# A change to a kernel

A Trainium2 kernel in Tile. Each change is traced through the code before it is run; then its result is given, and at the end why.

## The inputs

From the reference program:

~~~python
D_MODEL = 1024
BATCH = 1
SEQ = 256
DEPTH = 2
CTX_LEN = 256
GRID_W = 64
HEAD_DIM = 64
N_MOD = 9
D_FF = 2816
EPS = 1e-6
NEG_INF = -1e30
NA_HEADS = 4
NA_WIN_H_MAX = 8
NA_WIN_W = 16
NA_QCB = 16
NA_KCB = 32
NA_WIDTH = NA_HEADS * HEAD_DIM
POOL_WINDOWS = (2, 4, 8, 16)
POOL_GROUPS = 4
POOL_WIDTH = 256
POOL_GC = POOL_WIDTH // POOL_GROUPS
GQA_Q_HEADS = 8
GQA_KV_HEADS = 2
GQA_GROUP = GQA_Q_HEADS // GQA_KV_HEADS
GQA_QB = 128
GQA_Q_WIDTH = GQA_Q_HEADS * HEAD_DIM
GQA_KV_WIDTH = GQA_KV_HEADS * HEAD_DIM
ROPE_THETA = 10000.0
OFF_A_Q = 0
OFF_A_K = OFF_A_Q + NA_WIDTH
OFF_A_V = OFF_A_K + NA_WIDTH
OFF_B_U = OFF_A_V + NA_WIDTH
OFF_C_Q = OFF_B_U + POOL_WIDTH
OFF_C_K = OFF_C_Q + GQA_Q_WIDTH
OFF_C_V = OFF_C_K + GQA_KV_WIDTH
D_IN = OFF_C_V + GQA_KV_WIDTH
D_MIX = NA_WIDTH + POOL_WIDTH + GQA_Q_WIDTH
kernel_name = 'hybrid_na_pool_gqa_macaron_dit'
_drawn_inputs = setup_inputs
def setup_inputs(seed: int = 0) -> dict:
    key = jax.random.key(seed)
    ks = jax.random.split(key, 20)
    nrm = jax.random.normal
    f32 = jnp.float32
    return {
        'x': nrm(ks[0], (BATCH, SEQ, D_MODEL), f32),
        'c': nrm(ks[1], (BATCH, D_MODEL), f32),
        'ctx': nrm(ks[2], (BATCH, CTX_LEN, D_MODEL), f32),
        'c_ctx': nrm(ks[3], (D_MODEL,), f32),
        'w_ada': nrm(ks[4], (DEPTH, D_MODEL, N_MOD * D_MODEL), f32) * D_MODEL ** -0.5,
        'b_ada': nrm(ks[5], (DEPTH, N_MOD * D_MODEL), f32) * 0.02,
        'norm_g': 1.0 + 0.05 * nrm(ks[6], (DEPTH, 3, D_MODEL), f32),
        'ffn1_up': nrm(ks[7], (DEPTH, D_MODEL, 2 * D_FF), f32) * D_MODEL ** -0.5,
        'ffn1_down': nrm(ks[8], (DEPTH, D_FF, D_MODEL), f32) * D_FF ** -0.5,
        'ffn2_up': nrm(ks[9], (DEPTH, D_MODEL, 2 * D_FF), f32) * D_MODEL ** -0.5,
        'ffn2_down': nrm(ks[10], (DEPTH, D_FF, D_MODEL), f32) * D_FF ** -0.5,
        'w_in': nrm(ks[11], (DEPTH, D_MODEL, D_IN), f32) * D_MODEL ** -0.5,
        'w_out': nrm(ks[12], (DEPTH, D_MIX, D_MODEL), f32) * D_MIX ** -0.5,
        'na_rpb': nrm(ks[13], (DEPTH, NA_HEADS, 2 * NA_WIN_H_MAX - 1, 2 * NA_WIN_W - 1), f32) * 0.1,
        'pool_w': nrm(ks[14], (DEPTH, POOL_GROUPS, POOL_GC, POOL_GC), f32) * POOL_GC ** -0.5,
        'pool_scale': 1.0 + 0.1 * nrm(ks[15], (DEPTH, POOL_WIDTH), f32),
        'q_norm_g': 1.0 + 0.05 * nrm(ks[16], (DEPTH, HEAD_DIM), f32),
        'k_norm_g': 1.0 + 0.05 * nrm(ks[17], (DEPTH, HEAD_DIM), f32),
        'final_g': 1.0 + 0.05 * nrm(ks[18], (D_MODEL,), f32),
    }
def setup_inputs(seed=0):
    import zlib
    import numpy as np
    out = dict(_drawn_inputs(seed))
    spreads = {}
    factors = {'na_rpb': 8.0, 'q_norm_g': 8.0, 'k_norm_g': 8.0}
    for name, (base, spread) in spreads.items():
        noise = np.random.default_rng([zlib.crc32(name.encode()), seed]).standard_normal(out[name].shape)
        drawn = base * np.exp(spread * noise) if base else spread * noise
        out[name] = __import__('jax').numpy.asarray(drawn.astype(out[name].dtype))
    for name, factor in factors.items():
        out[name] = (out[name] * factor).astype(out[name].dtype)
    return out
~~~

## The kernel

This version passes the check below. Parts that the changes do not touch are left out, as marked.

~~~python
from contextlib import ExitStack
import numpy as np
import concourse.bass as bass
import concourse.tile as tile
from concourse import mybir
from concourse._compat import with_exitstack
F32 = mybir.dt.float32
F32R = mybir.dt.float32r
I32 = mybir.dt.int32
AF = mybir.ActivationFunctionType
ALU = mybir.AluOpType
AX = mybir.AxisListType
D = 1024
KD = 8
TX = 256
NT = 512
DFF = 2816
NEG = -1.0e30
EPS = 1e-6
RSQRT_MAGIC = 1597463007.0 - 4194304.0
FPARTS = [(0, 8), (8, 6), (14, 8)]
RAW_BUFS = 3
NA_LOOK = 5
GQA_LOOK = 3
LOOKS = (((0, 6),), ((0, 6),))
ADAQ = lambda nc: nc.sync
ADA_AHEAD = 2
ADA_RATE = 1.3
ADA_TOT = 22.0
T2K = 12
W_BUFS = 7
@with_exitstack
def dit_kernel(
    ctx: ExitStack,
    tc: tile.TileContext,
    x, c, ctx_in, c_ctx, w_ada, b_ada, norm_g,
    ffn1_up, ffn1_down, ffn2_up, ffn2_down, w_in, w_out,
    na_rpb, pool_w, pool_scale, q_norm_g, k_norm_g, final_g,
    k_ident, k_rot, k_rope, k_mask, k_pool, k_edge,
    out,
):
    nc = tc.nc
    PSUM = bass.MemoryType.PSUM
    const = ctx.enter_context(tc.tile_pool(name="const", bufs=1))
    rawp = ctx.enter_context(tc.tile_pool(name="rawp", bufs=RAW_BUFS))
    wp = ctx.enter_context(tc.tile_pool(name="wp", bufs=W_BUFS))
    actp = ctx.enter_context(tc.tile_pool(name="actp", bufs=2))
    tmp = ctx.enter_context(tc.tile_pool(name="tmp", bufs=3))
    small = ctx.enter_context(tc.tile_pool(name="small", bufs=3))
    dramp = ctx.enter_context(tc.tile_pool(name="dramp", bufs=1, space=bass.MemoryType.DRAM))
    ps_mm = ctx.enter_context(tc.tile_pool(name="ps_mm", bufs=5, space=PSUM))
    ps_aux = ctx.enter_context(tc.tile_pool(name="ps_aux", bufs=2, space=PSUM))
    ps_ada = ctx.enter_context(tc.tile_pool(name="ps_ada", bufs=1, space=PSUM))
    PE, ACT, DVE, POOL, SP = nc.tensor, nc.scalar, nc.vector, nc.gpsimd, nc.sync
    hT = const.tile([128, KD, NT], F32, name="hT")
    ident = const.tile([128, 128], F32, name="ident")
    rot = const.tile([128, 128], F32, name="rot")
    rope = const.tile([128, 2, TX], F32, name="rope")
    mask = const.tile([128, 64], mybir.dt.uint32, name="mask")
    ones = const.tile([128, 1], F32, name="ones")
    hind = const.tile([128, 2], F32, name="hind")
    colsA = const.tile([128, 112], F32, name="colsA")
    colsB = const.tile([128, 112], F32, name="colsB")
    sc = const.tile([128, KD, 32], F32, name="sc")
    modT = const.tile([128, 144, 2], F32, name="modT")
    gsc = const.tile([128, 6, KD, 2], F32, name="gsc")
    hgt = const.tile([128, 4, KD, 2], F32, name="hgt")
    bm = const.tile([128, 2048], F32, name="bm")
    edge = const.tile([128, 2, 4, 8], F32, name="edge")
    pwbd = const.tile([128, 2, 128], F32, name="pwbd")
    def mm_bank(dt=F32):
        return ps_mm.tile([128, 512], dt, tag="mm", name="mm")
    def aux_bank():
        return ps_aux.tile([128, 512], F32, tag="aux", name="aux")
    pending = []
    clock = [0.0]
    def later(us, fn):
        pending.append([clock[0] + us, fn])
    def tick(us):
        clock[0] += us
        while True:
            ready = [p for p in pending if p[0] <= clock[0]]
            if not ready:
                return
            p = min(ready, key=lambda q: q[0])
            pending.remove(p)
            p[1]()
    def flush():
        while pending:
            p = min(pending, key=lambda q: q[0])
            pending.remove(p)
            p[1]()
    stream = []
    st = {"load": 0, "raws": 0, "split": 0, "out": 0}
    slots = {}
    def add_main(src3, shape, splits):
        stream.append(("main", src3, shape, splits))
    def add_ada(g, k):
        stream.append(("ada", g, k))
    extra = []
    borrowed = set()
    def emit_load():
# ... lines 103 to 106 left out
        else:
            st["raws"] += 1
            raw = rawp.tile([128, 2048], F32, tag="raw", name="raw")
# ... lines 110 to 130 left out
    def loads():
        while raw_wants and st["raws"] < RAW_BUFS:
            st["raws"] += 1
            raw_wants.pop(0)()
        while st["load"] < len(stream) and (st["raws"] < RAW_BUFS or stream[st["load"]][0] == "main" and extra):
            emit_load()
    ada_ps = {}
    def ada_quantum(g, k, raw):
        if k == 0:
            ada_ps[g] = ps_ada.tile([128, 512], F32, tag="ada", name="ada")
        ps = ada_ps[g]
        for j in range(4):
            PE.matmul(out=ps[32 * j:32 * j + 32, :], lhsT=sc[:, k, :], rhs=raw[:, j * 512:(j + 1) * 512], start=(k == 0), stop=(k == KD - 1))
        st["raws"] -= 1
        loads()
        if k == KD - 1:
            sb = ada_rows(ada_ps.pop(g))
            later(5.0, lambda: ada_columns(sb, [2 * g, 2 * g + 1], 2))
    ada_load, ada_todo = [], []
    def ada_step():
        st["due"] = st.get("due", 0) + (2 if not ada_todo or ada_todo[0][0] == 2 else ADA_RATE)
        while st["due"] >= 1:
            st["due"] -= 1
            ada_one()
    def ada_one():
        while ada_load and len(ada_todo) < ADA_AHEAD + 1:
            m, h, k = ada_load.pop(0)
            raw = tmp.tile([128, 512], F32, tag="t2k", bufs=T2K, name="ada_raw")
            ADAQ(nc).dma_start(out=raw, in_=w_ada[m // 9, k * 128:(k + 1) * 128, m % 9 * D + h * 512:m % 9 * D + (h + 1) * 512])
            ada_todo.append((m, h, k, raw))
        if not ada_todo or len(ada_todo) <= ADA_AHEAD and ada_load:
            return
        m, h, k, raw = ada_todo.pop(0)
        if h + k == 0:
            st["out"] += 1
            ada_ps["acc"] = wp.tile([128, 2, D], F32, tag="w", name="ada_acc")
        acc = ada_ps["acc"]
        for s in range(2):
            o, col = acc[:, s, h * 512:(h + 1) * 512], sc[:, k, s:s + 1]
            if k == 0:
                ACT.activation(out=o, in_=raw, func=AF.Copy, scale=col)
            else:
                DVE.scalar_tensor_tensor(out=o, in0=raw, scalar=col, in1=o, op0=ALU.mult, op1=ALU.add)
        if h == 1 and k == KD - 1:
            later(5.0 if m == 2 else ADA_TOT, lambda: ada_total(m, acc))
    def ada_total(m, acc):
        ps = ps_ada.tile([128, 512], F32, tag="ada", name="ada")
        for j in range(4):
            PE.matmul(out=ps[32 * j:32 * j + 32, :].rearrange("p (s f) -> p s f", s=2), lhsT=ones.to_broadcast([128, 32]),
                      rhs=acc[:, :, j * 256:(j + 1) * 256], start=True, stop=True)
        st["out"] -= 1
        tick(0.86)
        sb = ada_rows(ps)
        later(5.0, lambda: ada_columns(sb, [m], 1))
        pump()
    def ada_rows(ps):
        sb = tmp.tile([128, 512], F32, tag="t2k", bufs=T2K, name="adasb")
        ACT.copy(out=sb, in_=ps)
        return sb
    def ada_columns(sb, ms, n):
        tp = aux_bank()
        sel = ident.rearrange("p (j w) -> p j w", j=4)[:, :, 0:n]
        for q in range(4):
            PE.matmul(out=tp[:, q * 4 * n:(q + 1) * 4 * n].rearrange("p (j s) -> p j s", j=4), lhsT=sb[:, q * 128:(q + 1) * 128], rhs=sel, start=True, stop=True)
        for i, m in enumerate(ms):
            l, mod = divmod(m, 9)
            sl = modT[:, l * 72 + mod * 8:l * 72 + mod * 8 + 8, :]
            if n == 1:
                v, o = tp[:, 0:16].rearrange("p (s q j) -> p j q s", s=2, q=2), sl.rearrange("p (j q) s -> p j q s", j=4)
            else:
                v, o = tp[:, 0:32].rearrange("p (q j s) -> p j q s", q=4, j=4)[:, 2 * i:2 * i + 2], sl.rearrange("p (j q) s -> p j q s", j=2)
            bsrc = (colsB if l else colsA)[:, mod * 8:mod * 8 + 8].rearrange("p (j q) -> p j q", j=o.shape[1])
            DVE.tensor_tensor(out=o, in0=v, in1=bsrc[:, :, :, None].to_broadcast(list(o.shape)), op=ALU.add)
            derived(l, mod)
    def derived(l, mod):
        sl = modT[:, l * 72 + mod * 8:l * 72 + mod * 8 + 8, :]
        i = mod // 3
        if mod % 3 == 1:
            o = 72 + i * 8
            DVE.scalar_tensor_tensor(
                out=gsc[:, l * 3 + i], in0=sl, scalar=1.0,
                in1=(colsB if l else colsA)[:, o:o + 8, None].to_broadcast([128, 8, 2]), op0=ALU.add, op1=ALU.mult)
        elif mod in (2, 8):
            DVE.tensor_scalar(out=hgt[:, l * 2 + (mod == 8)], in0=sl, scalar1=0.5, scalar2=None, op0=ALU.mult)
    def next_main(force=False):
        while (force or not st.get("hold")) and st["split"] < len(stream) and stream[st["split"]][0] == "ada" and ("raw", st["split"]) in slots:
            _, g, k = stream[st["split"]]
            raw = slots.pop(("raw", st["split"]))
            st["split"] += 1
            later(0.0, lambda g=g, k=k, raw=raw: ada_quantum(g, k, raw))
        return ("raw", st["split"]) in slots and stream[st["split"]][0] == "main"
    def run_ada():
        i = st["split"]
        if i < len(stream) and stream[i][0] == "ada" and st.get("sub", 0) == 0 and ("raw", i) in slots:
            _, g, k = stream[i]
            st["split"] += 1
            ada_quantum(g, k, slots.pop(("raw", i)))
            tick(0.93)
            return True
        return False
    def emit_split(between=None):
        if not next_main(True):
            tick(0.0)
            assert next_main(True)
        i, j = st["split"], st.get("sub", 0)
        _, src, shape, splits = stream[i]
        raw = slots[("raw", i)]
# ... lines 238 to 241 left out
        w = wp.tile([128, 2, 1024], F32R, tag="w", name="w")
# ... lines 243 to 252 left out
        if j == len(splits):
            slots.pop(("raw", i))
            if i not in borrowed:
                st["raws"] -= 1
            i, j = i + 1, 0
# ... lines 258 to 262 left out
    def pump():
        while st["out"] < st["look"] and next_main():
            emit_split()
    def take():
        while st["nslot"] <= st["take"]:
            emit_split()
        s = slots.pop(("w", st["take"]))
        st["take"] += 1
        return s
    def done(n=1):
        st["out"] -= n
        pump()
    MM = {512: 0.2138, 256: 0.1079}
    def mm3(ps, pairs, n, start, stop):
        last = len(pairs) - 1
        for i, ((wh, wl), (ah, al)) in enumerate(pairs):
            PE.matmul(out=ps, lhsT=wh, rhs=ah, start=start and i == 0, stop=False)
            PE.matmul(out=ps, lhsT=wh, rhs=al, start=False, stop=False)
            PE.matmul(out=ps, lhsT=wl, rhs=ah, start=False, stop=stop and i == last)
            tick(3 * MM[n])
    def wcol(slot, k, j):
        return slot[0][:, k, j * 128:(j + 1) * 128], slot[1][:, k, j * 128:(j + 1) * 128]
    def acol(a, k, lo, hi):
        return a[:, 0, k, lo:hi], a[:, 1, k, lo:hi]
    accs = {}
    adds = []
    def acc_chunk(vs, k):
        lo, hi = vs[0] * TX, vs[-1] * TX + TX
        if k == 0:
            if 0 in vs:
                accs["sum"] = tmp.tile([128, NT], F32, tag="acc", bufs=1, name="acc")
# ... lines 294 to 297 left out
        sq = tmp.tile([128, NT], F32, tag="t2k", bufs=T2K, name="sq")[:, 0:hi - lo]
# ... lines 299 to 302 left out
        else:
            acc = accs["sum"]
            adds.append(lambda: DVE.tensor_tensor(out=acc[:, lo:hi], in0=acc[:, lo:hi], in1=sq, op=ALU.add))
            later(0.9, lambda: adds and adds.pop(0)())
    def rsqrt(ps, n, scale):
        vv = small.tile([128, 40], F32, tag="rs_v", name="rs_v")[:, 0:n]
        y = small.tile([128, 40], F32, tag="rs_y", name="rs_y")[:, 0:n]
        t = small.tile([128, 40], F32, tag="rs_t", name="rs_t")[:, 0:n]
        DVE.tensor_scalar(out=vv, in0=ps, scalar1=0.5 * scale, scalar2=0.5 * EPS, op0=ALU.mult, op1=ALU.add)
        DVE.tensor_scalar(out=y.bitcast(I32), in0=vv.bitcast(I32), scalar1=-0.5, scalar2=RSQRT_MAGIC, op0=ALU.mult, op1=ALU.add)
        for _ in range(3):
# ... lines 314 to 316 left out
            else:
                DVE.tensor_tensor(out=t, in0=y, in1=y, op=ALU.mult)
                DVE.tensor_tensor(out=t, in0=t, in1=vv, op=ALU.mult)
            DVE.scalar_tensor_tensor(out=y, in0=t, scalar=1.5, in1=y, op0=ALU.subtract, op1=ALU.mult, reverse0=True)
        return y
    rstds = {}
    def stat(v):
        while adds:
            adds.pop(0)()
        ps = aux_bank()
        terms = accs[v]
        for tb in range(2):
            for i, s in enumerate(terms):
                PE.matmul(out=ps[:, tb:tb + 1], lhsT=s[:, tb * 128:(tb + 1) * 128], rhs=ones, start=(i == 0), stop=(i == len(terms) - 1))
        rstds[v] = rsqrt(ps[:, 0:2], 2, 1.0 / D)
    def spread(v):
        rb = aux_bank()
        for tb in range(2):
            PE.matmul(out=rb[:, tb * 128:(tb + 1) * 128], lhsT=rstds[v][:, tb:tb + 1].to_broadcast([128, 128]), rhs=ident, start=True, stop=True)
        return rb
    def apply(v, i, a, pace=0.0, rb=None):
        rb = rb or spread(v)
        cols = slice(v * TX, v * TX + TX)
        l, n = divmod(i, 3)
        ts = {}
        def low(k):
            ah, al = acol(a, k, v * TX, v * TX + TX)
            sh = modT[:, l * 72 + 3 * n * 8 + k, v:v + 1]
            if k not in ts:
                return
            DVE.scalar_tensor_tensor(out=al, in0=ts.pop(k), scalar=sh, in1=ah.bitcast(F32), op0=ALU.add, op1=ALU.subtract)
        def step(k):
            if k < KD:
                t = ts[k] = tmp.tile([128, TX], F32, tag="nt", bufs=3, name="nt")
                DVE.scalar_tensor_tensor(out=t, in0=hT[:, k, cols], scalar=gsc[:, i, k, v:v + 1], in1=rb[:, 0:TX], op0=ALU.mult, op1=ALU.mult)
                ACT.activation(out=acol(a, k, v * TX, v * TX + TX)[0], in_=t, func=AF.Identity, bias=modT[:, l * 72 + 3 * n * 8 + k, v:v + 1])
            if k:
                low(k - 1)
        nxt = [0]
        def upto(k):
            while nxt[0] <= min(k, KD):
                nxt[0] += 1
                step(nxt[0] - 1)
        upto.low = low
        for k in range(KD + 1 if pace is not None else 0):
            if pace and k:
                later(pace * k, lambda k=k: upto(k))
            else:
                upto(k)
        return upto
    def act_tile(dt=F32R):
        t = actp.tile([128, 8192], dt, tag="act", name="act")
        return t.rearrange("p (s k t) -> p s k t", s=2, k=KD)
    def resid(ps, k, v, gate):
        cols = slice(v * TX, v * TX + TX)
        DVE.scalar_tensor_tensor(out=hT[:, k, cols], in0=ps, scalar=gate[:, k, v:v + 1], in1=hT[:, k, cols], op0=ALU.mult, op1=ALU.add)
    def halves(both):
        return (0, 1) if both else (0,)
    def proj_out(src, kl, ppair, gate, both, final, after):
        n = NT if both else TX
        nsl = KD // ppair
        for i in range(nsl - 2 if final else nsl):
            s = take()
            pss = [mm_bank() for _ in range(ppair)]
            for k in range(kl):
                for j in range(ppair):
                    mm3(pss[j][:, 0:n], [(wcol(s, k, j), src(k, 0, n))], n, k == 0, k == kl - 1)
            for j in range(ppair):
                for v in halves(both):
                    resid(pss[j][:, v * TX:v * TX + TX], ppair * i + j, v, gate)
                if final:
                    acc_chunk(halves(both), ppair * i + j)
            done()
            ada_step()
        if not final:
            return
        sl = [take() for _ in range(2)]
        for v in halves(both):
            for i in range(2):
                for j in range(ppair):
                    ch = ppair * (nsl - 2 + i) + j
                    ps = mm_bank()
                    mm3(ps[:, 0:TX], [(wcol(sl[i], k, j), src(k, v * TX, v * TX + TX)) for k in range(kl)], TX, True, True)
                    resid(ps[:, 0:TX], ch, v, gate)
                    acc_chunk((v,), ch)
            after(v)
        st["out"] -= 2
        later(6.0, pump)
    def boundary(i):
        a = {}
        did = {}
        def go(v):
            if ("go", v) not in did:
                st_(v)
                did["go", v] = True
                if "t" not in a:
                    a["t"] = act_tile()
                did[v] = apply(v, i, a["t"], 0.8)
        def st_(v):
            if ("st", v) not in did:
                did["st", v] = True
                stat(v)
        def after(v):
            later(1.4, lambda: st_(v))
            later(3.5, lambda: go(v))
        def need(v, k):
            go(v)
            did[v](k + 1)
        a["need"] = need
        return a, after
    def by_halves(sl, a, both, evac):
        for v in halves(both):
            pss = [mm_bank(), mm_bank()]
            for k in range(KD):
                a["need"](v, k)
                for j in range(2):
                    for b in range(2):
                        mm3(pss[b][:, j * TX:(j + 1) * TX], [(wcol(sl[b][j], k, 0), acol(a["t"], k, v * TX, v * TX + TX))], TX, k == 0 and j == 0, k == KD - 1 and j == 1)
            evac(v, pss)
        done(4)
    def up_evac(pa, pb, g, m, nm, lo, hi):
        shp = "p (m t) -> p m t"
        n = nm * (hi - lo)
        s = tmp.tile([128, 512], F32, tag="t2k", bufs=T2K, name="sil")
        u = tmp.tile([128, 512], F32, tag="t2k", bufs=T2K, name="gf")
        ACT.activation(out=s[:, 0:n], in_=pa[:, 0:n], func=AF.Silu)
        def rest():
            DVE.tensor_tensor(out=u[:, 0:n], in0=s[:, 0:n], in1=pb[:, 0:n], op=ALU.mult)
            uv = u[:, 0:n].rearrange(shp, m=nm)
            gh, gl = g[:, 0, m:m + nm, lo:hi], g[:, 1, m:m + nm, lo:hi]
            ACT.copy(out=gh, in_=uv)
            DVE.tensor_tensor(out=gl, in0=uv, in1=gh.bitcast(F32), op=ALU.subtract)
        return rest
    def ffn(a, gate, both, after, split_first, prep=None, mods=()):
        n = NT if both else TX
        ada_load.extend((m, h, k) for m in mods for h in range(2) for k in range(KD))
        for pi, (f0, nf) in enumerate(FPARTS):
            if pi == 1 and prep:
                prep()
            g = act_tile()
            m = 0
            if "products" in a and pi == 0:
                pss = a["products"]()
                for i in range(2):
                    up_evac(pss[2 * i], pss[2 * i + 1], g, i, 1, 0, n)()
                m = 2
            elif pi == 0 and split_first:
                sl = [take() for _ in range(4)]
                by_halves((sl[0::2], sl[1::2]), a, both, lambda v, pss: up_evac(pss[0], pss[1], g, 0, 2, v * TX, v * TX + TX)())
                m = 2
            while m < nf:
                pa, pb = mm_bank(), mm_bank()
                s = take()
                mm3(pa[:, 0:n], [(wcol(s, k, 0), acol(a["t"], k, 0, n)) for k in range(KD)], n, True, True)
                rest = up_evac(pa, pb, g, m, 1, 0, n)
                done()
                ada_step()
                s = take()
                mm3(pb[:, 0:n], [(wcol(s, k, 0), acol(a["t"], k, 0, n)) for k in range(KD)], n, True, True)
                rest()
                done()
                ada_step()
                m += 1
            proj_out(lambda k, lo, hi, g=g: acol(g, k, lo, hi), nf, 1, gate, both, pi == 2, after)
    def ffn_stream(up, down):
        c0 = lambda v: v[:, :, 0:128]
        c1 = lambda v: v[:, :, 128:256]
        for f0, nf in FPARTS:
            for fj in range(f0 * 128, (f0 + nf) * 128, 128):
                srcs = [up[:, o + fj:o + fj + 128].rearrange("(k p) f -> p k f", p=128) for o in (0, DFF)]
                add_main(srcs, (KD, 256), [c0, c1])
            for dp in range(4):
                add_main(down[f0 * 128:(f0 + nf) * 128, dp * 256:(dp + 1) * 256].rearrange("(k p) d -> p k d", p=128), (nf, 256), [c0, c1])
    def attn_stream(l, ada=()):
        ada = list(ada)
        w = w_in[l]
        c0 = lambda v: v[:, :, 0:128]
        c1 = lambda v: v[:, :, 128:256]
        k0 = lambda v: v[:, 0:4, :]
        k1 = lambda v: v[:, 4:8, :]
        def blk(lo):
            return w[:, lo:lo + 256].rearrange("(k p) f -> p k f", p=128)
        def fill():
            if ada:
                add_ada(*ada.pop(0))
        add_main(blk(256), (KD, 256), [c0, c1])
        add_main(blk(1536), (KD, 256), [c0, c1])
        add_main(blk(0), (KD, 256), [c0, c1])
        add_main(blk(512), (KD, 256), [k0, k1])
        add_main(blk(768), (KD, 256), [k0, k1])
        for j in range(2):
            srcs = [w[:, 1024 + t * 256 + j * 128:1024 + t * 256 + j * 128 + 128].rearrange("(k p) f -> p k f", p=128) for t in range(2)]
            cc = [lambda v, i=i: v.rearrange("p k (t c) -> p (k t) c", t=2)[:, :, i * 64:(i + 1) * 64] for i in range(2)]
            add_main(srcs, (KD, 256), cc)
        for part in range(2):
            for dq in range(2):
                for _ in range((0, 4, len(ada), 0)[2 * part + dq]):
                    fill()
                src = w_out[l][part * 512:(part + 1) * 512, dq * 512:(dq + 1) * 512].rearrange("(k p) d -> p k d", p=128)
                add_main(src, (4, 512), [lambda v: v[:, :, 0:256], lambda v: v[:, :, 256:512]])
    def attn_prep(l):
        if l == 0:
            ACT.dma_start(out=mask, in_=k_mask)
            ACT.dma_start(out=rot, in_=k_rot)
            ACT.dma_start(out=edge, in_=k_edge)
            ACT.dma_start(out=rope, in_=k_rope.rearrange("s p t -> p s t"))
        POOL.memset(bm, NEG)
        POOL.memset(pwbd, 0.0)
        for g in range(4):
            p0 = 64 * (g % 2)
            SP.dma_start(out=pwbd[p0:p0 + 64, g // 2, p0:p0 + 64], in_=pool_w[l, g])
        tab = dramp.tile([4, 64, 465], F32, tag="tab", name="tab")
        SP.dma_start(out=tab, in_=bass.AP(tensor=na_rpb.tensor, offset=l * 4 * 465, ap=[[465, 4], [0, 64], [1, 465]]))
        def go():
            braw = rawp.tile([128, 2048], F32, tag="raw", name="braw")
            bv = braw.rearrange("p (t h k) -> p t h k", t=2, h=4)
            for r in range(4):
                for h in range(4):
                    src = bass.AP(tensor=tab.tensor, offset=tab.offset + h * 64 * 465 + (7 - r) * 31 + 15, ap=[[464, 64], [31, 4], [1, 64]])
                    POOL.dma_start(out=bv[64 * (r % 2):64 * (r % 2) + 64, r // 2, h, :].rearrange("p (a b) -> p a b", a=4), in_=src)
            def ready():
                DVE.copy_predicated(
                    out=bm.rearrange("p (t k) -> p t k", k=64),
                    mask=mask[:, None, :].to_broadcast([128, 32, 64]),
                    data=braw.rearrange("p (t k) -> p t k", k=64))
                st["raws"] -= 1
                loads()
            later(15.0, ready)
        raw_wants.append(go)
    qng = lambda l: colsB[:, 108 + l:109 + l]
    kng = lambda l: colsB[:, 110 + l:111 + l]
    def attention(l, a, both):
# ... lines 549 to 551 left out
        B = actp.tile([128, 8192], F32, tag="act", name="qkv")
        o0 = [0]
        def carve(n, pat, **kw):
            r = B[:, o0[0]:o0[0] + n].rearrange(pat, **kw)
            o0[0] += n
            return r
# ... lines 558 to 563 left out
        A = a["t"]
        bmv = bm.rearrange("p (t h k) -> p t h k", t=2, h=4)
        O = [None]
        sl = [take() for _ in range(4)]
        def key_tile():
            st["out"] += 1
            return wp.tile([128, 4, 512], F32R, tag="w", name="K")
        K = {("na", hp): key_tile() for hp in range(2)}
        def split_keys(kt, src, lo, hi):
            for i in range(2):
                for p0 in (0, 64):
                    ACT.copy(out=kt[p0:p0 + 64, i, lo:hi], in_=src[64 * i:64 * i + 64])
            for i in range(2):
                r = slice(64 * i, 64 * i + 64)
                DVE.tensor_tensor(out=kt[r, 2, lo:hi], in0=src[r], in1=kt[r, i, lo:hi].bitcast(F32), op=ALU.subtract)
        def split_queries(dst, src, scale=None):
            for i in range(2):
                r, o = slice(64 * i, 64 * i + 64), slice(64 - 64 * i, 128 - 64 * i)
                hi = dst[r, i]
                if scale is None:
                    ACT.copy(out=hi, in_=src[r])
                    DVE.tensor_tensor(out=dst[o, i], in0=src[r], in1=hi.bitcast(F32), op=ALU.subtract)
                else:
                    ACT.activation(out=hi, in_=src[r], func=AF.Copy, scale=scale)
                    DVE.scalar_tensor_tensor(out=dst[o, i], in0=src[r], scalar=scale, in1=hi.bitcast(F32), op0=ALU.mult, op1=ALU.subtract)
        def rotate(q, n):
            rp = aux_bank()
            rv = rp[:, 0:n * TX].rearrange("p (c t) -> p c t", c=n)
            for i in range(n):
                PE.matmul(out=rv[:, i, :], lhsT=rot, rhs=q[:, i, :], start=True, stop=True)
            t = tmp.tile([128, 512], F32, tag="t2k", bufs=T2K, name="rot_t")
            tv = t[:, 0:n * TX].rearrange("p (c t) -> p c t", c=n)
            DVE.tensor_tensor(out=tv, in0=rv, in1=rope[:, 1:2, :].to_broadcast([128, n, TX]), op=ALU.mult)
            POOL.tensor_tensor(out=q, in0=q, in1=rope[:, 0:1, :].to_broadcast([128, n, TX]), op=ALU.mult)
            def add():
                DVE.tensor_tensor(out=q, in0=q, in1=tv, op=ALU.add)
            later(1.5, add)
        ksq = tmp.tile([128, 512], F32, tag="t2k", bufs=T2K, name="ksq")
# ... lines 602 to 607 left out
            def fin():
                rb = aux_bank()
                for tb in range(4):
                    for g in range(2):
                        PE.matmul(out=rb[64 * g:64 * g + 64, tb * 128:(tb + 1) * 128], lhsT=rk[:, 2 * tb + g:2 * tb + g + 1].to_broadcast([128, 64]), rhs=ident, start=True, stop=True)
                DVE.tensor_tensor(out=kc, in0=kc, in1=rb, op=ALU.mult)
                vt = aux_bank()
                for tb in range(4):
                    PE.transpose(vt[:, tb * 128:(tb + 1) * 128], vcT[:, tb * 128:(tb + 1) * 128], ident)
                ACT.copy(out=vc.rearrange("p b f -> p (b f)"), in_=vt)
            later(7.0, fin)
        def evac_k(v, pss):
            lo, hi = v * TX, v * TX + TX
            for hp in range(2):
                split_keys(K["na", hp], pss[0][:, hp * TX:(hp + 1) * TX], lo, hi)
            ACT.activation(out=kc[:, lo:hi], in_=pss[1][:, 0:TX], func=AF.Copy, scale=kng(l))
            ACT.activation(out=ksq[:, lo:hi], in_=pss[1][:, 0:TX], func=AF.Square)
            ACT.copy(out=vcT[:, lo:hi], in_=pss[1][:, TX:NT])
# ... lines 626 to 628 left out
        Q = {}
        for j in range(2):
# ... lines 631 to 633 left out
            for v in halves(both):
                if v:
                    q = tmp.tile([128, 512], F32R, tag="t2k", bufs=T2K, name="qst")
# ... lines 637 to 641 left out
        def token_major(dst, n):
            s0, s1 = take(), take()
            for tb in range(n):
                ps = mm_bank()
                for k in range(KD):
                    s = s0 if k < 4 else s1
                    mm3(ps[:, 0:TX], [(acol(A, k, tb * 128, tb * 128 + 128), (s[0][:, k % 4, :], s[1][:, k % 4, :]))], TX, k == 0, k == KD - 1)
                    if k % 4 == 3:
                        yield
                (ACT.copy if tb % 2 else DVE.tensor_copy)(out=dst[:, tb, :], in_=ps[:, 0:TX])
            done(2)
        for _ in token_major(va, 4):
            pass
        pmd = [tmp.tile([128, 512], F32, tag="t2k", bufs=T2K, name="pmd") for _ in range(2)]
        for b in range(2):
            ACT.dma_start(out=pmd[b].rearrange("p (g t) -> p g t", g=4), in_=k_pool[b])
        rq8 = small.tile([128, 40], F32, tag="rq8", bufs=1, name="rq8")
        PT = {}
        def queries(br, kind, hs):
            v, c = int(br == "c"), hs[0]
            if (kind, v, c) not in Q:
                q = tmp.tile([128, 512], F32R, tag="t2k", bufs=T2K, name="qst").rearrange("p (i t) -> p i t", i=2)
                split_queries(q, qc[:, c, v * TX:v * TX + TX])
                Q[kind, v, c] = q
            return Q[kind, v, c]
        def scores(br, kind, hs, t):
# ... lines 668 to 672 left out
            S = [mm_bank() for _ in hs]
# ... lines 674 to 676 left out
            for tt in ((t,) if br == "x" else (0, 1)):
                for i in range(2):
                    r = slice(64 * i, 64 * i + 64)
                    o = S[i] if br == "x" else S[i][:, tt * TX:(tt + 1) * TX]
                    PE.matmul(out=o, lhsT=q[:, i, tt * 128:(tt + 1) * 128], rhs=kt[:, i, keys], start=True, stop=False)
                    PE.matmul(out=o, lhsT=q[r, i, tt * 128:(tt + 1) * 128], rhs=kt[r, 2, keys], start=False, stop=True)
            tick(0.9)
            return [soft(br, kind, h, t, S[i]) for i, h in enumerate(hs)]
        def soft(br, kind, h, t, S):
            n = 1 if br == "x" else 2
            w = 512 // n
            nm = small.tile([128, 8], F32, tag="nm", bufs=6, name="nm")
            P = tmp.tile([128, 512], F32, tag="t2k", bufs=T2K, name="P")
            if br == "x" and kind == "na":
                DVE.tensor_tensor(out=S[:, 0:TX], in0=S[:, 0:TX], in1=bmv[:, t, h, :], op=ALU.add)
            DVE.tensor_reduce(out=nm[:, 0:n], in_=S.rearrange("p (n k) -> p n k", n=n), axis=AX.X, op=ALU.max, negate=True)
            rq = None
            if kind == "gqa":
                rq = rq8[:, t * 8 + h:t * 8 + h + 1] if br == "x" else rq8[:, 16 + h:16 + h + 9:8]
                DVE.tensor_tensor(out=nm[:, 0:n], in0=nm[:, 0:n], in1=rq, op=ALU.mult)
            for i in range(n):
                kw = dict(scale=rq[:, i:i + 1]) if rq is not None else {}
                ACT.activation(out=P[:, i * w:(i + 1) * w], in_=S[:, i * w:(i + 1) * w], func=AF.Exp, bias=nm[:, i:i + 1], accum_out=nm[:, 2 + i:3 + i], **kw)
            def norm():
                DVE.reciprocal(out=nm[:, 4:4 + n], in_=nm[:, 2:2 + n])
                for i in range(n):
                    DVE.tensor_scalar(out=P[:, i * w:(i + 1) * w], in0=P[:, i * w:(i + 1) * w], scalar1=nm[:, 4 + i:5 + i], scalar2=None, op0=ALU.mult)
            return P, norm
        def flip(br, kind, hs, t, Ps):
            nkb = 4 if br == "x" else 2
            for h, (P, _) in zip(hs, Ps):
                key = (br, kind, h // 2)
                if key not in PT:
                    PT[key] = [wp.tile([128, 2, nkb, TX], F32, tag="w", name="PT"), 0]
# ... lines 711 to 724 left out
                if PT[key][1] == nkb:
                    if O[0] is None:
                        ready.append(key)
                    else:
                        later(0.9, lambda key=key: pv(*key))
        ready = []
        missing = [0]
# ... lines 732 to 748 left out
        def run(jobs, fill):
            prev = None
            for n, job in enumerate(jobs + [None]):
                if prev:
                    for _, norm in prev[1]:
                        norm()
                cur = (job, scores(*job)) if job else None
                fill()
                if prev:
# ... lines 758 to 763 left out
        def rest_in():
            yield from token_major(u, nb)
            qst.append(mm_bank())
            for j in range(2):
                sl = [take(), take()]
                for i in range(2):
# ... lines 770 to 778 left out
                    sq = tmp.tile([128, 512], F32, tag="t2k", bufs=T2K, name="qsq")
                    ACT.activation(out=sq[:, 0:nx], in_=ps[:, 0:nx], func=AF.Square)
                    def qstat(sq=sq, cchunk=cchunk):
                        for tb in range(nb):
                            o = tb * 8 + cchunk
                            PE.matmul(out=qst[0][:, o:o + 5:4], lhsT=sq[:, tb * 128:(tb + 1) * 128], rhs=hind, start=True, stop=True)
                    later(3.0, qstat)
                    yield
                later(3.0, lambda j=j: rotate(qc[:, 2 * j:2 * j + 2, 0:TX], 2))
        gate = modT[:, l * 72 + 40:l * 72 + 48, :]
        def rest_out():
            for i in range(4):
                s = take()
                for j in range(2):
                    ps = mm_bank()
                    for k in range(4):
                        mm3(ps[:, 0:nx], [(wcol(s, k, j), acol(O[0], k, 0, nx))], nx, k == 0, k == 3)
                        if k % 2 == 1:
                            yield
                    for v in halves(both):
                        resid(ps[:, v * TX:v * TX + TX], 2 * i + j, v, gate)
                done()
        def pooled(v):
# ... lines 802 to 812 left out
            y = tmp.tile([128, 512], F32, tag="t2k", bufs=T2K, name="y")
            ACT.copy(out=y, in_=ps)
            def fin():
                ps2 = mm_bank()
                for ch in range(2):
                    PE.matmul(out=ps2[:, ch * TX:(ch + 1) * TX], lhsT=pwbd[:, ch, :], rhs=y[:, ch * TX:(ch + 1) * TX], start=True, stop=True)
                for ch in range(2):
                    s = colsB[:, 104 + 2 * l + ch:105 + 2 * l + ch]
                    oh, ol = acol(O[0], 2 + ch, v * TX, v * TX + TX)
                    ACT.activation(out=oh, in_=ps2[:, ch * TX:(ch + 1) * TX], func=AF.Copy, scale=s)
                    DVE.scalar_tensor_tensor(out=ol, in0=ps2[:, ch * TX:(ch + 1) * TX], scalar=s, in1=oh.bitcast(F32), op0=ALU.mult, op1=ALU.subtract)
                missing[0] -= 1
            later(3.0, fin)
        def steps(gen, us):
            t0 = clock[0]
            while clock[0] < t0 + us:
                if next(gen, "end") == "end":
                    return
        st["look"] = NA_LOOK
        st["hold"] = True
        gen = rest_in()
        run([("x", "na", (2 * hp, 2 * hp + 1), t) for hp in range(2) for t in range(2)], lambda: steps(gen, 2.6))
# ... lines 835 to 841 left out
        def rq_ready():
            rq = rsqrt(qst[0][:, 0:nb * 8], nb * 8, 1.0 / 64)
            DVE.tensor_scalar(out=rq8[:, 0:nb * 8], in0=rq, scalar1=0.125, scalar2=None, op0=ALU.mult)
        later(3.5, rq_ready)
        first = [lambda key=key: pv(*key) for key in ready] + [lambda v=v: pooled(v) for v in halves(both)]
        missing[0] = len(first) + (2 if both else 0)
        gen = rest_out()
        started = [0]
        def fill():
            if first:
                first.pop(0)()
                return
            started[0] += 1
            if started[0] % 2 and started[0] > 2 or not run_ada():
                if not missing[0]:
                    steps(gen, 1.2)
            pump()
        if not both:
            for _ in range(2):
                first.pop(0)()
# ... lines 862 to 865 left out
        run(jobs, fill)
        for _ in gen:
            pass
        flush()
        st["out"] -= 1
        st["hold"] = False
        def look(n):
            st["look"] = n
            pump()
        for us, n in LOOKS[l]:
            later(us, lambda n=n: look(n))
        tick(0.0)
        return O[0]
    def w_out_phase(l, O, both, after):
        gate = modT[:, l * 72 + 40:l * 72 + 48, :]
        proj_out(lambda k, lo, hi: acol(O, 4 + k, lo, hi), 4, 2, gate, both, True, after)
    ada_all = [[(g, k) for k in range(KD)] for g in range(9)]
    ffn_stream(ffn1_up[0], ffn1_down[0])
    attn_stream(0, ada_all[3])
    ffn_stream(ffn2_up[0], ffn2_down[0])
    ffn_stream(ffn1_up[1], ffn1_down[1])
    attn_stream(1, ada_all[8])
    ffn_stream(ffn2_up[1], ffn2_down[1])
    with tc.manual_schedule():
        rowsA = tmp.tile([128, 512], F32, tag="t2k", bufs=T2K, name="rowsA")[:, 0:128]
        r128 = lambda ap: ap.rearrange("(r f) -> r f", f=128)
        xin = actp.tile([128, 8192], F32, tag="act", name="xin")
        xv = xin[:, 0:4096].rearrange("p (b d) -> p b d", b=4)
        for b in range(4):
            SP.dma_start(out=xv[:, b, :], in_=(x, ctx_in)[b // 2][0, b % 2 * 128:(b % 2 + 1) * 128, :])
        ACT.dma_start(out=ident, in_=k_ident)
        ACT.dma_start(out=rowsA[96:104, :], in_=r128(c[0]))
        ACT.dma_start(out=rowsA[104:112, :], in_=r128(c_ctx))
        POOL.dma_start(out=rowsA[0:72, :], in_=r128(b_ada[0]))
        POOL.dma_start(out=rowsA[72:96, :], in_=norm_g[0].rearrange("n (r f) -> (n r) f", f=128))
        extra += [xin[:, 4096:6144], xin[:, 6144:8192]]
        def half_load(h, k2):
            raw = xv[:, 2 * k2 - 4:2 * k2 - 2, :].rearrange("p b d -> p (b d)") if h and k2 > 1 else rawp.tile([128, 2048], F32, tag="raw", name="raw")
            for i in range(2):
                r0 = (2 * k2 + i) * 128
                SP.dma_start(out=raw[:, i * D:(i + 1) * D].rearrange("p (m f) -> p m f", m=2),
                             in_=w_ada[0, r0:r0 + 128, 0:2 * D].rearrange("p (m f) -> p m f", m=2)[:, :, h * 512:(h + 1) * 512])
            return raw
# ... lines 909 to 911 left out
        warm = small.tile([128, 8], F32, tag="nm", bufs=6, name="nm")
# ... lines 913 to 917 left out
        def load_pair(v, k2):
# ... lines 919 to 924 left out
            sq = tmp.tile([128, 512], F32, tag="t2k", bufs=T2K, name="sq0")
# ... lines 926 to 929 left out
            else:
                acc = accs["pair"]
                DVE.tensor_tensor(out=acc, in0=acc, in1=sq, op=ALU.add)
        def half_ada(ps, h, k2, raw):
            for i in range(2):
                for m in range(2):
                    j = 2 * i + m
                    PE.matmul(out=ps[32 * j:32 * j + 32, :], lhsT=sc[:, 2 * k2 + i, :], rhs=raw[:, j * 512:(j + 1) * 512],
                              start=(k2 == 0), stop=(k2 == 3))
        def half_finish(ps, h, between=None):
            sb = tmp.tile([128, 512], F32, tag="t2k", bufs=T2K, name="adasb")
# ... lines 941 to 945 left out
            for q in range(4):
                PE.matmul(out=tp[:, q * 8:(q + 1) * 8].rearrange("p (j s) -> p j s", j=4), lhsT=sb[:, q * 128:(q + 1) * 128], rhs=sel, start=True, stop=True)
            mods = modT[:, 0:16, :].rearrange("p (m c) s -> p m c s", m=2)[:, :, 4 * h:4 * h + 4]
            bias = colsA[:, 0:16].rearrange("p (m c) -> p m c", m=2)[:, :, 4 * h:4 * h + 4]
            v = tp[:, 0:32].rearrange("p (q i m s) -> p i m q s", q=4, i=2, m=2)
            part = small.tile([128, 40], F32, tag="rs_t", name="part")[:, 0:16].rearrange("p (m q s) -> p m q s", m=2, q=4)
            DVE.tensor_tensor(out=part, in0=v[:, 0], in1=bias[:, :, :, None].to_broadcast([128, 2, 4, 2]), op=ALU.add)
            DVE.tensor_tensor(out=mods, in0=v[:, 1], in1=part, op=ALU.add)
            DVE.scalar_tensor_tensor(out=gsc[:, 0, 4 * h:4 * h + 4], in0=mods[:, 1], scalar=1.0,
                                     in1=colsA[:, 72 + 4 * h:76 + 4 * h, None].to_broadcast([128, 4, 2]), op0=ALU.add, op1=ALU.mult)
        psA = ps_ada.tile([128, 512], F32, tag="ada", name="ada")
        for k2 in range(2):
# ... lines 958 to 983 left out
        rbs = [spread(v) for v in range(2)]
        ups = [apply(v, 0, a["t"], None, rbs[v]) for v in range(2)]
        def chunks(ks):
            for k in ks:
                for v in range(2):
                    ups[v](k)
            if ks[-1] % 4 == 3:
                for v in range(2):
                    ups[v].low(ks[-1])
        def first():
            ps = [mm_bank() for _ in range(4)]
            def dense(i, ks):
                for k in ks:
                    for j in (2 * i, 2 * i + 1):
                        mm3(ps[j], [(wcol(sl[j], k, 0), acol(a["t"], k, 0, NT))], NT, k == 0, k == KD - 1)
# ... lines 999 to 1002 left out
            psB = ps_ada.tile([128, 512], F32, tag="ada", name="ada")
# ... lines 1004 to 1017 left out
        def late_cols():
            rowsB = tmp.tile([128, 512], F32, tag="t2k", bufs=T2K, name="rowsB")[:, 0:128]
            SP.dma_start(out=rowsB[0:72, :], in_=r128(b_ada[1]))
            SP.dma_start(out=rowsB[72:96, :], in_=norm_g[1].rearrange("n (r f) -> (n r) f", f=128))
            SP.dma_start(out=rowsB[96:104, :], in_=r128(final_g))
            SP.dma_start(out=rowsB[104:108, :], in_=pool_scale.rearrange("l (r f) -> (l r) f", f=128))
            for i in range(2):
                SP.dma_start(out=rowsB[108:110, i * 64:(i + 1) * 64], in_=q_norm_g)
                SP.dma_start(out=rowsB[110:112, i * 64:(i + 1) * 64], in_=k_norm_g)
            def turn():
                pb = aux_bank()
                PE.transpose(pb[:, 0:112], rowsB[0:112, :], ident[0:112, 0:112])
                DVE.tensor_copy(out=colsB, in_=pb[:, 0:112])
            later(20.0, turn)
        later(25.0, late_cols)
        for l in range(2):
            both = l == 0
            nxt, after = boundary(3 * l + 1)
            ffn(a, hgt[:, 2 * l], True, after, True, lambda l=l: attn_prep(l), (13, 14, 15) if l else (2, 3, 4, 5, 8))
            O = attention(l, nxt, both)
            nxt2, after2 = boundary(3 * l + 2)
            w_out_phase(l, O, both, after2)
            if not both:
                flush()
            if l == 0:
                a, after3 = boundary(3)
                ffn(nxt2, hgt[:, 1], True, after3, True, None, (9, 10, 11, 12))
            else:
                ffn(nxt2, hgt[:, 3], False, lambda v: None, True)
        flush()
        stat(0)
        rf = rstds[0]
        res = actp.tile([128, 8192], F32, tag="act", name="res")
        rv = res[:, 0:2048].rearrange("p (b d) -> p b d", b=2)
        gv = res[:, 2048:4096].rearrange("p (k t) -> p k t", k=KD)
        for k in range(KD):
            ACT.activation(out=gv[:, k, :], in_=hT[:, k, 0:TX], func=AF.Copy, scale=colsB[:, 96 + k:97 + k])
        for hd in range(2):
            for b in range(2):
                ps = mm_bank()
                for j in range(4):
                    PE.transpose(ps[:, j * 128:(j + 1) * 128], gv[:, 4 * hd + j, b * 128:(b + 1) * 128], ident)
                DVE.tensor_scalar(out=rv[:, b, hd * 512:(hd + 1) * 512], in0=ps, scalar1=rf[:, b:b + 1], scalar2=None, op0=ALU.mult)
                SP.dma_start(out=out[0, b * 128:(b + 1) * 128, hd * 512:(hd + 1) * 512], in_=rv[:, b, hd * 512:(hd + 1) * 512])
def _constants():
# ... lines 1063 to 1071 left out
    inv = (np.float32(10000.0) ** (-np.arange(0, 32, 2, dtype=np.float32) / np.float32(32))).astype(np.float32)
    ar = (pos // 64).astype(np.float32)[:, None] * inv[None]
    ac = (pos % 64).astype(np.float32)[:, None] * inv[None]
    head = np.concatenate([ar, ar, ac, ac], axis=1)
    ang = np.concatenate([head, head], axis=1).T
    rope = np.stack([np.cos(ang), np.sin(ang)]).astype(np.float32)
    col = np.arange(128) % 64
    kcol = np.arange(64)
    w0 = np.clip(col - 8, 0, 48)[:, None]
    mask = ((kcol[None] >= w0) & (kcol[None] < w0 + 16)).astype(np.uint32)
    pool = np.zeros((256, 4, 256), np.float32)
    for g, w in enumerate((2, 4, 8, 16)):
# ... lines 1084 to 1090 left out
_INS = ['x', 'c', 'ctx', 'c_ctx', 'w_ada', 'b_ada', 'norm_g', 'ffn1_up', 'ffn1_down', 'ffn2_up', 'ffn2_down',
        'w_in', 'w_out', 'na_rpb', 'pool_w', 'pool_scale', 'q_norm_g', 'k_norm_g', 'final_g']
_CONST = ['k_ident', 'k_rot', 'k_rope', 'k_mask', 'k_pool', 'k_edge']
_OUTS = [((1, 256, 1024), 'float32')]
def kernel(**inputs):
# ... lines 1096 to 1100 left out
    for name in _INS + _CONST:
        a = np.ascontiguousarray(inputs[name] if name in inputs else consts[name])
        arrays[f"in_{name}_dram"] = a
        args.append(nc.dram_tensor(f"in_{name}_dram", a.shape, mybir.dt.from_np(a.dtype), kind="ExternalInput").ap())
    for i, (shape, dtype) in enumerate(_OUTS):
        dt = mybir.dt.from_np(np.dtype(dtype))
        args.append(nc.dram_tensor(f"out_{i}_dram", shape, dt, kind="ExternalOutput").ap())
# ... lines 1108 to 1113 left out
~~~

## The check

Each version is built for the chip and then run in the instruction-level simulator with its race detector on. The run must end, and the outputs must be finite and agree with the reference within bounds. A version can fail by a data race, a semaphore race, a deadlock, NaN or inf, wrong values, a read of memory that it has not written, or a refusal by the build. The simulator fills memory that was never written with NaN and refuses most reads of bytes that still belong to an earlier tile. Tile gives a tile its slot at its first write; tiles of one tag take their slots in the order in which the code first writes them, while other ready work may be reordered; a deadlock over slots is found when the kernel is built.

## Change 1, to the kernel above

~~~diff
--- before.py
+++ after.py
@@ -25,7 +25,8 @@
 LOOKS = (((0, 6),), ((0, 6),))
 ADAQ = lambda nc: nc.sync
 ADA_AHEAD = 2
-ADA_RATE = 1.3
+MODS = ((2, 3, 4, 5, 6, 7), (8, 9, 10, 11, 12), (13, 14, 15, 16, 17))
+ADA_RATE = 1.7
 ADA_TOT = 22.0
 T2K = 12
 W_BUFS = 7
@@ -148,7 +149,7 @@
             later(5.0, lambda: ada_columns(sb, [2 * g, 2 * g + 1], 2))
     ada_load, ada_todo = [], []
     def ada_step():
-        st["due"] = st.get("due", 0) + (2 if not ada_todo or ada_todo[0][0] == 2 else ADA_RATE)
+        st["due"] = st.get("due", 0) + (2 if not ada_todo or ada_todo[0][0] in (2, 8) else ADA_RATE)
         while st["due"] >= 1:
             st["due"] -= 1
             ada_one()
@@ -172,7 +173,7 @@
             else:
                 DVE.scalar_tensor_tensor(out=o, in0=raw, scalar=col, in1=o, op0=ALU.mult, op1=ALU.add)
         if h == 1 and k == KD - 1:
-            later(5.0 if m == 2 else ADA_TOT, lambda: ada_total(m, acc))
+            later(5.0 if m in (2, 8) else ADA_TOT, lambda: ada_total(m, acc))
     def ada_total(m, acc):
         ps = ps_ada.tile([128, 512], F32, tag="ada", name="ada")
         for j in range(4):
@@ -881,10 +882,10 @@
         proj_out(lambda k, lo, hi: acol(O, 4 + k, lo, hi), 4, 2, gate, both, True, after)
     ada_all = [[(g, k) for k in range(KD)] for g in range(9)]
     ffn_stream(ffn1_up[0], ffn1_down[0])
-    attn_stream(0, ada_all[3])
+    attn_stream(0)
     ffn_stream(ffn2_up[0], ffn2_down[0])
     ffn_stream(ffn1_up[1], ffn1_down[1])
-    attn_stream(1, ada_all[8])
+    attn_stream(1)
     ffn_stream(ffn2_up[1], ffn2_down[1])
     with tc.manual_schedule():
         rowsA = tmp.tile([128, 512], F32, tag="t2k", bufs=T2K, name="rowsA")[:, 0:128]
@@ -1033,7 +1034,7 @@
         for l in range(2):
             both = l == 0
             nxt, after = boundary(3 * l + 1)
-            ffn(a, hgt[:, 2 * l], True, after, True, lambda l=l: attn_prep(l), (13, 14, 15) if l else (2, 3, 4, 5, 8))
+            ffn(a, hgt[:, 2 * l], True, after, True, lambda l=l: attn_prep(l), MODS[2 * l])
             O = attention(l, nxt, both)
             nxt2, after2 = boundary(3 * l + 2)
             w_out_phase(l, O, both, after2)
@@ -1041,7 +1042,7 @@
                 flush()
             if l == 0:
                 a, after3 = boundary(3)
-                ffn(nxt2, hgt[:, 1], True, after3, True, None, (9, 10, 11, 12))
+                ffn(nxt2, hgt[:, 1], True, after3, True, None, MODS[1])
             else:
                 ffn(nxt2, hgt[:, 3], False, lambda v: None, True)
         flush()
~~~

### Trace

1. The hunks in order.
- `MODS` is new; `ADA_RATE` goes from 1.3 to 1.7. Touches `ada_load` and the pacing of `ada_one` (tags `t2k`, `w`, `ada`).
- `ada_step`: rate 2 also while the head of `ada_todo` is m = 8.
- `ada_one`: the 5 µs delay to `ada_total` also applies to m = 8.
- `attn_stream(0)` and `attn_stream(1)` lose their "ada" entries; m = 6, 7, 16, 17 no longer come through `ada_quantum`.
- First FFN of layer l takes `MODS[2*l]`: (2..7) and (13..17).
- Second FFN of layer 0 takes (8..12); its gate `hgt[:, 1]` comes from m = 8.

2. Coverage. m = 0, 1 come from the prologue; `MODS` gives 2..17 once each. `w_ada[m // 9, ..., m % 9 * D + h*512 ...]` for m = 17 is layer 1, columns 8192..9215 of 9216. `derived(1, 8)` writes `hgt[:, 3]`. Every `modT` slice keeps one writer, and the removed `ada_quantum` work fed only `modT[48:64]` and `modT[128:144]`.

3. Calls of `ada_step` per FFN. With `products` or `split_first`, part 0 starts at m = 2: 6 × 2 = 12 steps, then 8 in `proj_out`. Part 1: 12 + 8. Part 2: 16 + 6. Total 62. First `resid` of a part-0 `proj_out` lies between steps 12 and 13. `w_out_phase` adds 4 − 2 = 2 steps. `attention` has no printed `ada_step`. Each mod is 16 items. `ada_one` fills `ada_todo` to 3 and always processes one item while any remain, so one call is one item.

4. FFN1 of layer 0, 96 items. Is the list finished? Head is item 2s at step s+1, so steps 1..8 run at rate 2 and finish m = 2. `ada_total` is due 5 µs after step 8, `ada_columns` 5 µs after that. Each step follows a tick of 8 × 3 × 0.2138 = 5.13 µs, so `ada_total` fires in the ninth block and `ada_columns` by the eleventh, before `resid` reads `hgt[:, 0]` after step 12. The other 80 items need 80/1.7 = 47.1, so 48 steps: done at step 56 of 62. Steps 57..62 find an empty list and add exactly 2, both consumed by empty calls. m = 3, 4 end at item 48, step 8 + 19 = 27; m = 7 ends at step 56, and its columns appear 27 µs later, far before `boundary(2)` reads m = 6, 7.

5. FFN2 of layer 0, the new timing. `ffn` extends `ada_load` with 80 items, then runs `by_halves` with no steps. Steps 1..8 at rate 2 process the 16 items of m = 8 (leftover fraction below 1 adds none, as 2 per step is exact). `later(5.0, ada_total)` is set at step 8; block nine ticks 5.13 µs, and it fires at the last tick (at 4.49 µs it is not yet due). Inside, `tick(0.86)`, then `later(5.0, ada_columns)`, which fires at the end of block ten. `derived(0, 8)` is emitted there. Blocks eleven and twelve follow, then `proj_out` emits `resid(..., gate)` with `gate = hgt[:, 1]`. The write is traced two blocks before the first read, so Tile orders it as a read after write.

6. Rest of FFN2: 64 items at 1.7 need 38 steps, ending at step 46. m = 9, 10 end at item 48 (step 27); `boundary(3)` reads them after step 62. m = 11 (gate `hgt[:, 2]`) ends at step 37. All are emitted ahead of their readers.

7. FFN1 of layer 1, 80 items. Step 1 sees an empty `ada_todo`, rate 2; 78 more need 46 steps: step 47. m = 13 (`gsc[:, 4]`) ends near step 10; m = 17 at step 47 plus 27 µs, with 15 steps of at least 5.13 µs left. Bias `colsB` is written by `turn` at about 45 µs on the clock; its first ada reader is m = 9 in FFN2. The last FFN has no mods, and its steps do nothing.

8. Accumulator slots, tag `w`, 7 bufs. Can more `ada_acc` tiles overlap than before? A mod takes 16/1.7 = 9.4 steps. The shortest step is part 1's `proj_out`: 6 × 0.641 = 3.85 µs, eight of them, so a mod spans at least 8 × 3.85 + 5.13 ≈ 36 µs, above `ADA_TOT` = 22. At most two accumulators are live, since the next one starts at once. With m = 8 the first is released after 5 µs. Each `st["out"] += 1` at `h + k == 0` is paired with `st["out"] -= 1` in `ada_total`, and `pump` stops at `st["out"] < st["look"]`, printed as 6. Two accumulators plus weights stay at 6; an accumulator added after a full pump makes 7, equal to `W_BUFS`. A second cannot be added before a `done()` lowers the count, as steps follow `done()` and `pump` then refills only to 6. The four-slot `take()` before `by_halves` and the K tiles in `attention` come when no accumulator is live: in layer 0, six steps plus the final halves (16 × 3 × 0.108 × 2 ≈ 10 µs) give 41 µs after step 56, beyond 22.

9. Closure capture: `acc = ada_ps["acc"]` is a local of `ada_one`, so the delayed lambda keeps the old tile when the next mod replaces the entry.

10. Tag `t2k`, 12 bufs. After any `ada_one`, at most 2 `ada_raw` tiles wait. They are read within the next step or two. Between steps, `up_evac` allocates 2 tiles per two steps, `acc_chunk` one, `adasb` one. A waiting tile sees about 2 + 2 + 1 newer allocations before its read. `adasb` lives 5 µs: up to two steps, 4 raws and 2 to 4 others, under 12. Lists end inside each FFN, so no raw tile is held through `attention`.

11. PSUM. Tag `ada` has one bank; each `ada_total` writes four quadrants with `start=True, stop=True`, and `ada_rows` copies it at once. Totals are at least 36 µs apart (m = 2 to 3 and 8 to 9 further). With `ada_quantum` gone from attention, no long-open group holds that bank. `aux_bank` in `ada_columns` is read directly by the DVE add.

12. Removed stream entries. In `attn_stream`, `len(ada)` = 0 and `fill` does nothing. `run_ada` returns False, so `fill` in `attention` calls `steps(gen, 1.2)` on each trip once `missing[0]` is 0. `rest_out` reads `O[0]` chunks 0..3 only under that guard; the final `for _ in gen` is unchanged. The clock no longer gains 0.93 per quantum, so can `missing[0]` stay nonzero until `run` ends? `pv` and the job list are left out (lines 732–748, 862–865). The printed delays are 0.9 and 3.0 µs, and `scores` ticks 0.9 per job; the quanta added at most a few µs. Earlier `w_out` loads only use free `raw` slots under `st["raws"] < RAW_BUFS`.

13. Weighing. No certain fault appears. The riskiest new access is `resid` reading `hgt[:, 1]` in FFN2; `later(5.0 if m in (2, 8) ...)` with rate 2 places its write two blocks earlier. Possible but unshown: a `w` slot deadlock at 7 live tiles, or `rest_out` running before pooled output in layer 1. The forecast is a pass.

Verdict before the run: it passes the check (chance of passing: 80 in 100).

### Result

The version passed the check.

## Why change 1 passed

A near version read memory that it had not written, or went out of bounds:

~~~text
RuntimeError: Attempt to read data for sbuf tensor gsc_95 (id: 17) accessed memory that's uninitialized
~~~

From that version to this one:

~~~diff
--- before.py
+++ after.py
@@ -27,5 +27,5 @@
 ADA_AHEAD = 2
 MODS = ((2, 3, 4, 5, 6, 7), (8, 9, 10, 11, 12), (13, 14, 15, 16, 17))
-ADA_RATE = 1.3
+ADA_RATE = 1.7
 ADA_TOT = 22.0
 T2K = 12
~~~

The change moves m = 6, 7 out of the attention stream into `MODS[0]`, so the first FFN must pace 96 items through `ada_one`. `derived(0, 7)` writes `gsc[:, 2]`, and `apply` reads it for `boundary(2)` from the last half of `w_out_phase` on, after that phase's 2 steps. The rule comes from the code and the message: the write must be emitted before that read, otherwise the read meets unwritten bytes.

The printed calls give 62 `ada_step`s in the FFN and 2 in `w_out_phase`. Steps 1..8 take m = 2 at rate 2, leaving 80 items.

With `ADA_RATE = 1.7`, 47 steps give 79.9 and 48 give 81.6, so m = 7 ends at step 56. `ada_total` and `ada_columns` follow about 28 µs later on the pacing clock, inside the 41 µs left in that FFN.

With `ADA_RATE = 1.3`, 56 steps give 72.8, so 8 items of m = 7 remain and `ada_total` is not yet scheduled; `flush()` runs only scheduled work. The message names `gsc_95` but no slice; the read is likely `scalar=gsc[:, i, k, v:v + 1]` with i = 2. In the original kernel 1.3 sufficed: 64 items took 50 steps, and m = 7 came through `ada_quantum`. A chip run: not run.

The trace in hindsight. Step 4 decided it: 80 items at 1.7 end at step 56 of 62. Step 6 has one false count: "m = 11 (gate `hgt[:, 2]`) ends at step 37". `st["due"]` carries 0.6 from the first FFN, 28 × 1.7 + 0.6 = 48.2, so it ends at step 36; the order holds. Steps 4 and 7 give 27 µs for the columns of m = 7 and m = 17; with the `tick(0.86)` in `ada_total` it is about 28. Step 2's "fed only `modT[48:64]` and `modT[128:144]`" is incomplete: through `derived` that work also wrote `gsc[:, 2]`, `gsc[:, 5]` and `hgt[:, 3]`. Step 13 ranked `hgt[:, 1]` riskiest, while the near version failed on `gsc`. Step 8 rested on the left-out starting value of `st["look"]`, step 12 on the left-out `pv` and job list. The pass settles both doubts for the check: no `w` slot deadlock, no early `rest_out` read.

To carry over. When work is added to a queue drained at a fixed rate per step, multiply the rate by the steps available before each result's first reader and compare with the item count, adding the scheduled delay to the final write.
